# Query/key RMS-norm sums of squares moved to split F32R matmuls, with GpSimd producing the residual and two attention-plan slots shifted

A Trainium2 kernel in raw Bass, reviewed for correctness before it was run.

## The reference

~~~python
import math
import jax, jax.numpy as jnp
from jax import lax
import numpy as np
D_MODEL = 2048
BATCH = 1
SEQ = 256
DEPTH = 1
DEC_BATCH = 8
DEC_SEQ = 16
PAST_LEN = 256
CHUNK = 64
N_META = 16
H_ATT = 4
DQK_ATT = 128
DV_ATT = 256
H_M = 4
DQK_M = 128
DV_M = 256
D_FF = 4 * D_MODEL
N_BUCKETS = 32
MAX_DISTANCE = 128
Q_BLOCK = 128
M_BLOCK = 64
EPS = 1e-6
NEG = -1e30
ATT_QK = H_ATT * 2 * DQK_ATT
ATT_V = H_ATT * DV_ATT
M_QK = H_M * DQK_M
M_V = H_M * DV_M
N_IN = 2 * ATT_QK + ATT_V + 2 * M_QK + M_V + 2 * H_M + M_V
kernel_name = 'hymba_diffattn_mlstm_stream_step'
def rms_norm(x, g):
    xf = x.astype(jnp.float32)
    y = xf * lax.rsqrt(jnp.mean(xf * xf, axis=-1, keepdims=True) + EPS)
    return (y * g.astype(jnp.float32)).astype(x.dtype)
def rel_bucket(rel):
    nb = N_BUCKETS // 2
    max_exact = nb // 2
    ret = jnp.where(rel > 0, nb, 0)
    n = jnp.abs(rel)
    nf = jnp.maximum(n, 1).astype(jnp.float32)
    large = max_exact + (jnp.log(nf / max_exact) / math.log(MAX_DISTANCE / max_exact) * (nb - max_exact)).astype(jnp.int32)
    large = jnp.minimum(large, nb - 1)
    return ret + jnp.where(n < max_exact, n, large)
def split_in(z):
    sizes = (ATT_QK, ATT_QK, ATT_V, M_QK, M_QK, M_V, H_M, H_M, M_V)
    idx = [int(c) for c in np.cumsum(sizes)[:-1]]
    return jnp.split(z, idx, axis=-1)
def project(xn, w_in, b_i, b_f, q_norm_g, k_norm_g):
    B, T, _ = xn.shape
    f32 = jnp.float32
    aq, ak, av, mq, mk, mv, mi, mf, mo = split_in(xn @ w_in)
    aq = rms_norm(aq.reshape(B, T, H_ATT, 2, DQK_ATT), q_norm_g)
    ak = rms_norm(ak.reshape(B, T, H_ATT, 2, DQK_ATT), k_norm_g)
    av = av.reshape(B, T, H_ATT, DV_ATT)
    mq = mq.reshape(B, T, H_M, DQK_M).astype(f32)
    mk = mk.reshape(B, T, H_M, DQK_M).astype(f32) * (DQK_M ** -0.5)
    mv = mv.reshape(B, T, H_M, DV_M).astype(f32)
    ig = mi.astype(f32) + b_i.astype(f32)
    lf = jax.nn.log_sigmoid(mf.astype(f32) + b_f.astype(f32))
    og = jax.nn.sigmoid(mo).reshape(B, T, H_M, DV_M)
    return aq, ak, av, mq, mk, mv, ig, lf, og
def diff_lambda(lq1, lk1, lq2, lk2, lam_init):
    f32 = jnp.float32
    return (jnp.exp(jnp.sum(lq1.astype(f32) * lk1.astype(f32)))
            - jnp.exp(jnp.sum(lq2.astype(f32) * lk2.astype(f32))) + lam_init)
def diff_attn_block(q, k, v, qpos, qchunk, kpos, kchunk, rel_bias, lam, lam_init, subln_g):
    s = jnp.einsum('bqhcd,bkhcd->bchqk', q, k, preferred_element_type=jnp.float32) * (DQK_ATT ** -0.5)
    bias = jnp.transpose(rel_bias[rel_bucket(kpos[None, :] - qpos[:, None])], (2, 0, 1))
    s = s + bias.astype(jnp.float32)
    s = jnp.where(kchunk[None, :] <= qchunk[:, None], s, NEG)
    p = jax.nn.softmax(s, axis=-1)
    w = p[:, 0] - lam * p[:, 1]
    o = jnp.einsum('bhqk,bkhd->bqhd', w.astype(v.dtype), v)
    return rms_norm(o, subln_g) * (1.0 - lam_init)
def diff_attn_prompt(q, k, v, pos, chunk, rel_bias, lam, lam_init, subln_g):
    B, L = q.shape[:2]
    nqb = -(-L // Q_BLOCK)
    pad = nqb * Q_BLOCK - L
    qp = jnp.pad(q, ((0, 0), (0, pad), (0, 0), (0, 0), (0, 0)))
    qp = jnp.moveaxis(qp.reshape(B, nqb, Q_BLOCK, H_ATT, 2, DQK_ATT), 1, 0)
    posp = jnp.pad(pos, (0, pad), mode='edge').reshape(nqb, Q_BLOCK)
    chp = jnp.pad(chunk, (0, pad), mode='edge').reshape(nqb, Q_BLOCK)
    def one(args):
        qb, qpb, qcb = args
        return diff_attn_block(qb, k, v, qpb, qcb, pos, chunk, rel_bias, lam, lam_init, subln_g)
    out = lax.map(one, (qp, posp, chp))
    return jnp.moveaxis(out, 0, 1).reshape(B, nqb * Q_BLOCK, H_ATT, DV_ATT)[:, :L]
def mlstm_chunkwise(q, k, v, ig, lf, C0, n0, m0, blk):
    B, L = q.shape[:2]
    nb = L // blk
    def to_blocks(a):
        return jnp.moveaxis(a.reshape((B, nb, blk) + a.shape[2:]), 1, 0)
    xs = tuple(to_blocks(a) for a in (q, k, v, ig, lf))
    causal = jnp.tril(jnp.ones((blk, blk), dtype=bool))
    def step(carry, blkin):
        C, n, m = carry
        qb, kb, vb, ib, fb = blkin
        bh = jnp.moveaxis(jnp.cumsum(fb, axis=1), 1, 2)
        ih = jnp.moveaxis(ib, 1, 2)
        D = bh[:, :, :, None] - bh[:, :, None, :] + ih[:, :, None, :]
        D = jnp.where(causal, D, NEG)
        inter = bh + m[:, :, None]
        mt = jnp.maximum(inter, jnp.max(D, axis=-1))
        A = jnp.exp(D - mt[..., None]) * jnp.einsum('bthd,bshd->bhts', qb, kb)
        iw = jnp.exp(inter - mt)
        num = (jnp.einsum('bhts,bshe->bthe', A, vb)
               + jnp.moveaxis(iw, 1, 2)[..., None] * jnp.einsum('bhed,bthd->bthe', C, qb))
        den = jnp.sum(A, axis=-1) + iw * jnp.einsum('bhd,bthd->bht', n, qb)
        den = jnp.maximum(jnp.abs(den), jnp.exp(-mt))
        h = num / jnp.moveaxis(den, 1, 2)[..., None]
        bl = bh[:, :, -1]
        g = bl[:, :, None] - bh + ih
        m_new = jnp.maximum(bl + m, jnp.max(g, axis=-1))
        sw = jnp.exp(g - m_new[..., None])
        dec = jnp.exp(bl + m - m_new)
        C_new = dec[..., None, None] * C + jnp.einsum('bhs,bshe,bshd->bhed', sw, vb, kb)
        n_new = dec[..., None] * n + jnp.einsum('bhs,bshd->bhd', sw, kb)
        return (C_new, n_new, m_new), h
    (C, n, m), hs = lax.scan(step, (C0, n0, m0), xs)
    h = jnp.moveaxis(hs, 0, 1).reshape(B, L, H_M, DV_M)
    return h, C, n, m
def merge_and_ffn(x, att, hm, og, mnorm_g, w_out, norm2_g, w_up, w_down):
    B, T, _ = x.shape
    hm = rms_norm(hm, mnorm_g.reshape(H_M, DV_M)).astype(x.dtype) * og
    mix = jnp.concatenate([att.reshape(B, T, ATT_V), hm.reshape(B, T, M_V)], axis=-1)
    x = x + mix @ w_out
    u = jax.nn.relu(rms_norm(x, norm2_g) @ w_up)
    return x + jnp.square(u) @ w_down
def setup_inputs(seed: int = 0) -> dict:
    key = jax.random.key(seed)
    ks = jax.random.split(key, 32)
    f32 = jnp.float32
    def nrm(k, shape, s):
        return s * jax.random.normal(k, shape, f32)
    return {
        'x_prompt': nrm(ks[0], (BATCH, SEQ, D_MODEL), 1.0),
        'x_sample': nrm(ks[1], (DEC_BATCH, DEC_SEQ, D_MODEL), 1.0),
        'cache_k': nrm(ks[2], (DEPTH, DEC_BATCH, PAST_LEN, H_ATT, 2 * DQK_ATT), 1.0),
        'cache_v': nrm(ks[3], (DEPTH, DEC_BATCH, PAST_LEN, H_ATT, DV_ATT), 1.0),
        'state_C': nrm(ks[4], (DEPTH, DEC_BATCH, H_M, DV_M, DQK_M), 1.0),
        'state_n': nrm(ks[5], (DEPTH, DEC_BATCH, H_M, DQK_M), 1.0),
        'state_m': nrm(ks[6], (DEPTH, DEC_BATCH, H_M), 1.0),
        'meta_tokens': nrm(ks[7], (N_META, D_MODEL), 1.0),
        'rel_bias': nrm(ks[8], (N_BUCKETS, H_ATT), 0.5),
        'norm1_g': 1.0 + nrm(ks[9], (DEPTH, D_MODEL), 0.02),
        'w_in': nrm(ks[10], (DEPTH, D_MODEL, N_IN), D_MODEL ** -0.5),
        'b_i': nrm(ks[11], (DEPTH, H_M), 0.1),
        'b_f': 3.0 + nrm(ks[12], (DEPTH, H_M), 0.1),
        'q_norm_g': 1.0 + nrm(ks[13], (DEPTH, DQK_ATT), 0.02),
        'k_norm_g': 1.0 + nrm(ks[14], (DEPTH, DQK_ATT), 0.02),
        'lambda_q1': nrm(ks[15], (DEPTH, DQK_ATT), 0.1),
        'lambda_k1': nrm(ks[16], (DEPTH, DQK_ATT), 0.1),
        'lambda_q2': nrm(ks[17], (DEPTH, DQK_ATT), 0.1),
        'lambda_k2': nrm(ks[18], (DEPTH, DQK_ATT), 0.1),
        'subln_g': 1.0 + nrm(ks[19], (DEPTH, DV_ATT), 0.02),
        'mnorm_g': 1.0 + nrm(ks[20], (DEPTH, M_V), 0.02),
        'w_out': nrm(ks[21], (DEPTH, D_MODEL, D_MODEL), D_MODEL ** -0.5),
        'norm2_g': 1.0 + nrm(ks[22], (DEPTH, D_MODEL), 0.02),
        'w_up': nrm(ks[23], (DEPTH, D_MODEL, D_FF), D_MODEL ** -0.5),
        'w_down': nrm(ks[24], (DEPTH, D_FF, D_MODEL), D_FF ** -0.5),
    }
def reference(x_prompt, x_sample, cache_k, cache_v, state_C, state_n, state_m, meta_tokens, rel_bias,
              norm1_g, w_in, b_i, b_f, q_norm_g, k_norm_g, lambda_q1, lambda_k1, lambda_q2, lambda_k2,
              subln_g, mnorm_g, w_out, norm2_g, w_up, w_down):
    f32 = jnp.float32
    B, S, _ = x_prompt.shape
    Bd, Td, _ = x_sample.shape
    Pc = cache_k.shape[2]
    L = S + N_META
    Lp = -(-L // M_BLOCK) * M_BLOCK
    pad = Lp - L
    meta = jnp.broadcast_to(meta_tokens.astype(x_prompt.dtype)[None], (B, N_META, D_MODEL))
    xp = jnp.concatenate([meta, x_prompt], axis=1)
    xs = x_sample
    p_pos = jnp.arange(L, dtype=jnp.int32)
    p_chunk = jnp.where(p_pos < N_META, -1, (p_pos - N_META) // CHUNK)
    s_kpos = jnp.arange(Pc + Td, dtype=jnp.int32)
    s_qpos = s_kpos[Pc:]
    def padt(a, val):
        return jnp.pad(a, ((0, 0), (0, pad)) + ((0, 0),) * (a.ndim - 2), constant_values=val)
    kp, vp, Cp, np_, mp = [], [], [], [], []
    ksl, vsl, Csl, nsl, msl = [], [], [], [], []
    for l in range(DEPTH):
        lam_init = 0.8 - 0.6 * math.exp(-0.3 * l)
        lam = diff_lambda(lambda_q1[l], lambda_k1[l], lambda_q2[l], lambda_k2[l], lam_init)
        aq, ak, av, mq, mk, mv, ig, lf, og = project(rms_norm(xp, norm1_g[l]), w_in[l], b_i[l], b_f[l],
                                                     q_norm_g[l], k_norm_g[l])
        att = diff_attn_prompt(aq, ak, av, p_pos, p_chunk, rel_bias, lam, lam_init, subln_g[l])
        hm, C, n, m = mlstm_chunkwise(padt(mq, 0.0), padt(mk, 0.0), padt(mv, 0.0), padt(ig, NEG), padt(lf, 0.0),
                                      jnp.zeros((B, H_M, DV_M, DQK_M), f32), jnp.zeros((B, H_M, DQK_M), f32),
                                      jnp.zeros((B, H_M), f32), M_BLOCK)
        xp = merge_and_ffn(xp, att, hm[:, :L], og, mnorm_g[l], w_out[l], norm2_g[l], w_up[l], w_down[l])
        kp.append(ak.reshape(B, L, H_ATT, 2 * DQK_ATT))
        vp.append(av)
        Cp.append(C)
        np_.append(n)
        mp.append(m)
        aq, ak, av, mq, mk, mv, ig, lf, og = project(rms_norm(xs, norm1_g[l]), w_in[l], b_i[l], b_f[l],
                                                     q_norm_g[l], k_norm_g[l])
        k_new = ak.reshape(Bd, Td, H_ATT, 2 * DQK_ATT)
        k_all = jnp.concatenate([cache_k[l].astype(k_new.dtype), k_new], axis=1).reshape(Bd, Pc + Td, H_ATT, 2, DQK_ATT)
        v_all = jnp.concatenate([cache_v[l].astype(av.dtype), av], axis=1)
        att = diff_attn_block(aq, k_all, v_all, s_qpos, s_qpos // CHUNK, s_kpos, s_kpos // CHUNK,
                              rel_bias, lam, lam_init, subln_g[l])
        hm, C, n, m = mlstm_chunkwise(mq, mk, mv, ig, lf, state_C[l].astype(f32), state_n[l].astype(f32),
                                      state_m[l].astype(f32), Td)
        xs = merge_and_ffn(xs, att, hm, og, mnorm_g[l], w_out[l], norm2_g[l], w_up[l], w_down[l])
        ksl.append(k_new)
        vsl.append(av)
        Csl.append(C)
        nsl.append(n)
        msl.append(m)
    y_prompt = xp[:, N_META:]
    y_sample = xs
    return (y_prompt, y_sample,
            jnp.stack(kp), jnp.stack(vp), jnp.stack(Cp), jnp.stack(np_), jnp.stack(mp),
            jnp.stack(ksl), jnp.stack(vsl), jnp.stack(Csl), jnp.stack(nsl), jnp.stack(msl))
_drawn_inputs = setup_inputs
def setup_inputs(seed=0):
    import zlib
    import numpy as np
    out = dict(_drawn_inputs(seed))
    spreads = {}
    factors = {'q_norm_g': 4.987, 'k_norm_g': 2.852, 'subln_g': 5.732, 'mnorm_g': 8.0, 'norm2_g': 3.436}
    for name, (base, spread) in spreads.items():
        noise = np.random.default_rng([zlib.crc32(name.encode()), seed]).standard_normal(out[name].shape)
        drawn = base * np.exp(spread * noise) if base else spread * noise
        out[name] = __import__('jax').numpy.asarray(drawn.astype(out[name].dtype))
    for name, factor in factors.items():
        out[name] = (out[name] * factor).astype(out[name].dtype)
    return out
~~~

## The kernel before

This version passed the check below.

Parts that the change does not touch are left out, as marked.

~~~python
import math
from contextlib import ExitStack
import concourse.bass as bass
from concourse import mybir
P = 128
D = 2048
KT = D // P
SEQ, BD, TD, PAST, META = 256, 8, 16, 256, 16
CHUNK = 64
NH, DQ, DV = 4, 128, 256
DFF = 4 * D
NS = BD * TD
NPR = META + SEQ
TOK = NS + NPR
ROWS = (NS, P, P, NPR - 2 * P)
STARTS = (NPR, 0, P, 2 * P)
SAMPLE = slice(NPR, TOK)
LIVE = slice(META, TOK)
TAIL = ROWS[3]
KEYS = PAST + TD
ATTW = NH * 2 * DQ
N_MQ = 2 * ATTW + NH * DV
N_GATE = N_MQ + 2 * NH * DQ + NH * DV
N_MO = N_GATE + 2 * NH
EPS = 1e-6
NEG = -1e30
BUCKETS, MAXDIST = 32, 128
SPAN = 2 * NPR
RELMAX = NPR - 1
LAM_INIT = 0.8 - 0.6 * math.exp(0.0)
ATT_SCALE = DQ ** -0.5
QKEYS = (P + META, NPR)
F32 = mybir.dt.float32
F32R = mybir.dt.float32r
ALU = mybir.AluOpType
ACT = mybir.ActivationFunctionType
T_QK = 0
T_AV = 16
T_M = 24
T_HEADS = 42
T_OUT = 48
T_OUT2 = 56
T_MLP = 64
GROUPS = 4
PER_GROUP = 2 * KT
T_END = T_MLP + GROUPS * PER_GROUP
X_TURNED = (range(8, 12), range(12, 16), (), ())
X_AHEAD, X_LATER = range(0, 6), (range(6, 8), range(8, 12), range(12, 16), ())
X_HALF = (P - META) // 2
# ... lines 50 to 54 left out
        self.of[key] = (bank, n)
        self.count[bank] = n + 1
    def __getitem__(self, key):
        return self.of[key]
STEPS = [x for n in range(BD) for x in (n, ("p", n // 2, n % 2))]
def is_stream(step):
    return isinstance(step, int)
def keys_of(step):
    return KEYS if is_stream(step) else QKEYS[step[2]]
def w_parts(step):
    if is_stream(step):
        return [(0, P), (P, P), (None, P)]
    nk = keys_of(step)
    return [(at, min(P, nk - at)) for at in range(0, nk, P)]
FIRST_PAIR, PER_PAIR, TILE_LATER = 4, 8, 4
KEYS_AT = (-4, -2)
STEP_AT = (("scores", 0), ("exp", 0), ("weights", 0), ("turn", 3), ("out", 4), ("osum", 4), ("oroot", 5), ("oturn", 7))
OUT_STEPS = ("osum", "oroot", "oturn")
HEAD_AT = (("rows", 0), ("decay", 0), ("scores", 1), ("expo", 1), ("ksw", 1), ("states", 2), ("weigh", 3), ("cn", 4),
           ("take0", 4), ("take1", 5), ("take2", 5), ("take3", 6), ("num", 6), ("hsum", 6), ("cp", 7), ("og", 7),
           ("hroot", 8), ("hturn", 11), ("gate", 11))
EXPO_LATE, EXPO_TAIL = 3 * P, 5 * P
DVX = DV + 2
PER_HEAD = 13
FIRST_HEAD = 2
def in_order(steps):
    return sorted(steps, key=lambda s: s[0])
def gate_plan():
    plan = [(n, "gate", n) for n in range(18)]
    plan += [(4, "rb", 0), (9, "rb", 1)]
    plan += [(1, "lamp", 0), (3, "lam", 0)]
    return in_order(plan)
AV_AHEAD = T_M - T_AV - 2
def live_only(t):
    return t < 8 or T_M <= t < T_M + NH or T_M + 16 <= t < T_OUT
def att_plan():
    last = 4 * (T_HEADS - T_M) - 1
    plan = [(1, "mask", 0)]
    plan += [(4 * (j - AV_AHEAD), "av", j) for j in range(AV_AHEAD, 8)] + [(4 * j + 2, "ko", j) for j in range(8)]
    for n, step in enumerate(STEPS):
        s = FIRST_PAIR + PER_PAIR * (n // 2) + TILE_LATER * (n % 2)
        if is_stream(step):
            plan += [(s + KEYS_AT[0], "keys", (step, 0)), (s + KEYS_AT[1], "keys", (step, 1))]
        plan += [(min(s + at, last), what, n) for what, at in STEP_AT]
    return in_order(plan)
def head_plan():
    last = 4 * (T_OUT - T_HEADS - 1)
    plan = [(FIRST_HEAD - 1, "enter", 0), (last + 1, "att_mix", 0), (last + 2, "att_mix", 1)]
    for h in range(NH):
        s = FIRST_HEAD + PER_HEAD * h
        for what, at in HEAD_AT:
            plan.append((s + at, "take", (h, int(what[4:]))) if what.startswith("take") else (s + at, what, h))
        plan.append((max(s + 12, last + 5 + h), "mix", h))
    plan.append((FIRST_HEAD + PER_HEAD * (NH - 1) + 10, "nout", 0))
    return in_order(plan)
GATE_PLAN, ATT_PLAN, HEAD_PLAN = gate_plan(), att_plan(), head_plan()
Y_PLAN = [(r, c) for c in range(4) for r in range(3)]
Y_STARTS = (NPR, META, META + P)
Y_OUT = 2 * len(Y_PLAN)
Y_OUT_SUMMED = 2 * 2 * 4
LAST_IN_BANK = [("nout")] + [(x, *y, NH - 1) for x, y in (("num", (0,)), ("num", (1,)), ("num", (2,)), ("cp", ()),
                                                          ("hT", (0,)), ("hT", (1,)))]
class Side:
# ... lines 118 to 120 left out
    def __call__(self):
        self.slot += 1
        while self.due is not None and self.due <= self.slot:
            self.due = next(self.work, None)
    def finish(self):
# ... lines 126 to 190 left out
def build(nc, x_prompt, x_sample, cache_k, cache_v, state_C, state_n, state_m, meta_tokens, rel_bias, norm1_g,
# ... lines 192 to 194 left out
          k_sample, v_sample, C_sample, n_sample, m_sample):
    ctx = ExitStack()
    uses = plan_banks()
    with ctx:
        def sb(name, shape, dt=F32, scope=None):
            return (scope or ctx).enter_context(nc.sbuf_tensor(name, shape, dt))
        def sem(name):
            return ctx.enter_context(nc.semaphore(name))
        bias_rows = nc.dram_tensor("bias_rows", [NH, P, SPAN], F32).ap()
        mv_mo = nc.dram_tensor("mv_mo", [2 * 2 * NH, P, TOK], F32).ap()
        gate_rows = nc.dram_tensor("gate_rows", [3, NH, TOK], F32).ap()
# ... lines 206 to 209 left out
        a_lo = sb("a_lo", [P, KT, TOK], F32R)
        with ExitStack() as s:
            y_rows = sb("y_rows", [P, 3, D], scope=s)
        zt = sb("zt", [P, 16, TOK])
        z = zt[:].rearrange("p j t -> p (j t)")
        m1 = sb("m1", [P, 8, TOK])
        stage = sb("stage", [P, 4, TOK])
        with ExitStack() as s:
            gz = sb("gz", [P, 4 * NH * DV], scope=s)
        with ExitStack() as s:
            av_rows = sb("av_rows", [P, 4, NH * DV], scope=s)
        C_rows = sb("C_rows", [P, BD, 2, P])
        C_T = sb("C_T", [P, BD, DVX])
        gate8, fpre, ipre, lf, bcum, mrow, arow, crow, emrow, swrow = (
            gz[:, n * TOK:(n + 1) * TOK] for n in range(10))
        iwrow = gate8
        ident = sb("ident", [P, P])
        ones = sb("ones", [P, P])
        rstd_x = sb("rstd_x", [P, TOK])
        o_rows = sb("o_rows", [P, 2, DV])
        ocol = sb("ocol", [P, 2, 6])
        n_sq = sb("n_sq", [P, 2, TOK])
        n_y = sb("n_y", [P, 2, TOK])
        n_t = sb("n_t", [P, TOK])
        g1 = sb("g1", [P, KT])
        g1_rows = sb("g1_rows", [KT, P])
        g2 = sb("g2", [P, KT])
        g_q = sb("g_q", [P, 1])
        g_k = sb("g_k", [P, 1])
        g_sub = sb("g_sub", [P, 2])
        g_m = sb("g_m", [P, NH * 2])
        m0 = sb("m0", [NH, BD])
        m_out = sb("m_out", [NH, BD + 1])
        cols = sb("cols", [P, 2, 4, NH])
        emcol = sb("emcol", [P, 3, NH])
        hc = sb("hc", [P, 9, 3])
# ... lines 246 to 251 left out
        y_st = sb("y_st", [P, 7, 3])
        gate_b = sb("gate_b", [NH, 2])
        relb = sb("relb", [NH * BUCKETS, 1])
        with ExitStack() as s:
            xn = sb("xn", [P, 4, D], scope=s)
            diag = sb("diag", [P, 4, P], scope=s)
            gw_raw = sb("gw_raw", [P, KT * 8 + P], scope=s)
            gw_hi = sb("gw_hi", [P, KT * 8 + P], F32R, scope=s)
            gw_lo = sb("gw_lo", [P, KT * 8 + P], F32R, scope=s)
            rb_b = sb("rb_b", [NH * BUCKETS, P], scope=s)
            oh = sb("oh", [NH * BUCKETS, SPAN], scope=s)
            rb_rows = sb("rb_rows", [P, NH, SPAN], scope=s)
        with ExitStack() as s:
            kc = sb("kc", [P, 2, ATTW], scope=s)
            vc = sb("vc", [P, 2, 2, NH * DV], scope=s)
            kT = sb("kT", [P, 8, PAST], scope=s)
            s_sb = sb("s_sb", [P, 2, KEYS], scope=s)
            w_sb = sb("w_sb", [P, 2, KEYS], scope=s)
            w_new = sb("w_new", [P, 2, P], scope=s)
            wT = sb("wT", [P, 2, 3, P], scope=s)
            bias_s = sb("bias_s", [P, KEYS], scope=s)
            bias_p = sb("bias_p", [P, NH, sum(QKEYS)], scope=s)
            smx = sb("smx", [P, 4, 2], scope=s)
            ko = sb("ko", [P, 4, P], scope=s)
            amask = s_sb
        with ExitStack() as s:
            cB = sb("cB", [P, NH, TOK], scope=s)
            iwB = sb("iwB", [P, NH, NS], scope=s)
            mvo = sb("mvo", [P, 2, 4, TOK], scope=s)
            og_abs = sb("og_abs", [P, 2, TOK], scope=s)
            k_rows = sb("k_rows", [P, 4, P], scope=s)
# ... lines 283 to 298 left out
        acc = [ctx.enter_context(nc.psum_tensor(f"acc{i}", [P, 512], F32)) for i in range(2)]
        ssb = ctx.enter_context(nc.psum_tensor("ssb", [P, 512], F32))
        bank = [ctx.enter_context(nc.psum_tensor(f"bank{i}", [P, 512], F32)) for i in range(5)]
        bank.append(ssb)
        raw_landed = [sem(f"raw_landed{i}") for i in range(4)]
        hi_ready, lo_ready, w_used = sem("hi_ready"), sem("lo_ready"), sem("w_used")
        acc_free = sem("acc_free")
        full = [sem(f"bank_full{i}") for i in range(6)]
        free = [sem(f"bank_free{i}") for i in range(6)]
# ... lines 308 to 312 left out
        def fill(e, key):
# ... lines 314 to 316 left out
            return bank[b]
        def filled(ins, key):
            ins.then_inc(full[uses[key][0]], 1)
        def take(e, key):
# ... lines 321 to 325 left out
        def read_out(e, *keys):
            for key in keys:
                b, n = uses[key]
                e.wait_ge(free[b], n + 1)
        def done(e, *keys):
            for key in keys:
                b, n = uses[key]
# ... lines 333 to 358 left out
        def split_lo(e, pair, j, after=None):
            for q in range(4):
                slot = 2 * j + q // 2
                e.wait_ge(hi_ready, 8 * pair + 4 * j + q + 1)
                e.tensor_tensor(w_lo[:, q], raw[:, slot, 4 * (q % 2):4 * (q % 2) + 4, :],
                                w_hi[:, q].bitcast(F32), ALU.subtract).then_inc(lo_ready, 1)
                if after:
                    after(q)
        def mm_tile(e, pair, j, hi, lo, before=None, after=None, at=slice(0, TOK), used=None):
            for q in range(4):
                out = acc[j][:, at]
                if q == 0 and not (isinstance(pair, int) and pair == 0):
                    e.wait_ge(acc_free, (2 * pair + j if used is None else used) - 1)
                e.wait_ge(lo_ready, 8 * pair + 4 * j + q + 1)
                if before:
# ... lines 374 to 388 left out
        def mm_out(e, t, after=None):
            half, c = out_at(t)
            def free(k, r):
                if half == 0 and c == 0:
                    if r < 2:
                        e.wait_ge(acc_free, T_OUT - 1 + r)
                    else:
                        read_out(e, ("o", STEPS[-1]))
# ... lines 397 to 426 left out
        def x2_due(t, q):
            if t == T_MLP:
                return [(), (12, 13, 14, 15), (), ()][q]
            n = 4 * (t - T_OUT2 - 2) + q - 1
            return (4 * (n // 8) + n % 8,) if 0 <= n < 24 and n % 8 < 4 else ()
        def x2_bank(k):
            if k == KT - 1:
                return bank[1]
            return down_banks[k // 4 % 2][k % 4 % 3]
        def mm_down(e, g, c2, half, tail=False):
            def products(kq, q, r):
                k = 4 * kq + q
# ... lines 439 to 441 left out
                out, rows = down_banks[half][r][:], slice(Y_STARTS[r], Y_STARTS[r] + P)
                e.matmul(out, a_hi[:, k, rows], hi_w, start=k == 0, stop=False, skip_group_check=True)
                e.matmul(out, a_hi[:, k, rows], lo_w, start=False, stop=False, skip_group_check=True)
                last = e.matmul(out, a_lo[:, k, rows], hi_w, start=False, stop=k == KT - 1, skip_group_check=True)
                if k == KT - 1 and r < 2:
                    last.then_inc(S("y_summed"), 1)
                if r == 2:
                    last.then_inc(w_used, 1)
            for kq in range(4):
                pair, j = g * KT + 4 * c2 + (T_MLP // 2 + KT // 2 + 2 * half + kq // 2), kq % 2
                for qs in ((0, 1, 2, 3),) if tail and kq == 3 else ((0,), (1,), (2,), (3,)):
                    e.wait_ge(lo_ready, 8 * pair + 4 * j + qs[-1] + 1)
                    e.wait_ge(S("u_lo_made"), KT * g + (4 * kq + qs[-1] + 3))
# ... lines 455 to 459 left out
        n_mean, n_root = stage[:, 0:2], stage[:, 2:4]
        def pair_cols(u):
            return LIVE if u < 4 else slice(0, TOK)
        @block.gpsimd
        def _(e):
            def dma(out, in_, name):
                return e.dma_start(out, in_).then_inc(S(name), 16)
            e.memset(ident[:], 0.0).then_inc(S("consts"), 1)
            e.memset(ones[:], 1.0).then_inc(S("consts"), 1)
            e.wait_ge(S("consts"), 2)
            e.affine_select(out=ident[:], in_=ident[:], compare_op=ALU.not_equal, fill=1.0, base=0,
                            pattern=[[-1, P]], channel_multiplier=1).then_inc(S("consts"), 1)
            dma(xn[0:META, 1], meta_tokens, "x_small")
            dma(xn[0:TAIL, 3], x_prompt[0, 2 * P - META:SEQ], "x_small")
            e.memset(gw_raw[:, KT * 8:], 0.0).then_inc(S("gw_padded"), 1)
            e.wait_ge(S("x_in3"), 16 * 4)
            with nc.allow_non_contiguous_dma("small parameters, one element per partition"):
                dma(gw_raw[:, 0:KT * 8].rearrange("p (k n) -> p k n", n=8),
                    w_in[0, :, N_GATE:N_MO].rearrange("(k p) n -> p k n", p=P), "gw_in")
                dma(g2[:], norm2_g[0].rearrange("(k p) -> p k", p=P), "params")
                dma(g_q[:], q_norm_g.rearrange("o p -> p o"), "params")
                dma(g_k[:], k_norm_g.rearrange("o p -> p o"), "params")
                dma(g_sub[:], subln_g[0].rearrange("(k p) -> p k", p=P), "params")
                dma(g_m[:], mnorm_g[0].rearrange("(k p) -> p k", p=P), "params")
                for n, l in enumerate((lambda_q1, lambda_k1, lambda_q2, lambda_k2)):
                    dma(lamv[:, n:n + 1], l.rearrange("o p -> p o"), "params")
                for h in range(NH):
                    dma(relb[BUCKETS * h:BUCKETS * (h + 1)], rel_bias[:, h:h + 1], "params")
                dma(gate_b[:, 0:1], b_i.rearrange("o h -> h o"), "params")
                dma(gate_b[:, 1:2], b_f.rearrange("o h -> h o"), "params")
                dma(m0[:], state_m[0].rearrange("b h -> h b"), "params")
# ... lines 491 to 505 left out
                                                        ap=[[SPAN - 1, 32], [1, KEYS]]), "bias_in")
                for i in range(2):
                    dma(bias_p[:, h, i * QKEYS[0]:i * QKEYS[0] + QKEYS[i]],
                        bass.AP(tensor=bias_rows.tensor, offset=at - META - P * i,
                                ap=[[SPAN - 1, P], [1, QKEYS[i]]]), "bias_in")
            dma(amask[:], attn_mask.rearrange("i p k -> p i k"), "bias_in")
            for b in range(2):
                dma(vc[:, b], cache_v[0, b].rearrange("(a p) h n -> p a (h n)", p=P), f"vc_in{b}")
            e.wait_ge(S("rows_exp"), 3)
            dma(gate_rows[0], crow[0:NH], "rows_out")
            dma(gate_rows[2, :, 0:NS], iwrow[0:NH, 0:NS], "rows_out")
            e.wait_ge(S("m_out_made"), 2)
            with nc.allow_non_contiguous_dma("small"):
                dma(m_sample[0].rearrange("b h -> h b"), m_out[:, 0:BD], "m_stored")
                dma(m_prompt[0].rearrange("o h -> h o"), m_out[:, BD:BD + 1], "m_stored")
            read_out(e, *[("av", j) for j in range(8)])
            dma(v_sample[0].rearrange("b t h n -> (b t) (h n)"), av_rows[:, 0], "v_stored")
            vp = v_prompt[0, 0].rearrange("t h n -> t (h n)")
            dma(vp[0:2 * P].rearrange("(r p) n -> p r n", p=P), av_rows[:, 1:3], "v_stored")
            dma(vp[2 * P:NPR], av_rows[0:TAIL, 3], "v_stored")
            for b in range(1, BD):
                done(e, ("kT", b - 1, 3))
                dma(kc[:], cache_k[0, b].rearrange("(a p) h n -> p a (h n)", p=P), "kc_in")
                if b >= 2:
                    done(e, ("o", b - 2))
                    dma(vc[:, b % 2], cache_v[0, b].rearrange("(a p) h n -> p a (h n)", p=P), f"vc_in{b % 2}")
            e.wait_ge(S("w_made"), len(STEPS))
            e.wait_ge(S("ko_out"), 48 * 8)
            done(e, ("o", STEPS[-1]))
            e.wait_ge(S("v_stored"), 48)
            e.wait_ge(S("rows_out"), 32)
# ... lines 537 to 573 left out
            with e.Fori(0, GROUPS) as g:
                with e.Fori(0, KT // 2) as i:
                    for j in range(2):
                        e.wait_ge(S("u_hi_made"), KT * g + 2 * i + j + 1)
                        e.tensor_tensor(a_lo[:, bass.ds(2 * i + j, 1), LIVE], n_sq[:, j:j + 1, LIVE],
                                        a_hi[:, bass.ds(2 * i + j, 1), LIVE].bitcast(F32),
                                        ALU.subtract).then_inc(S("u_lo_made"), 1)
            for n, (r, c) in enumerate(Y_PLAN[:-3]):
                e.wait_ge(S("y_added"), Y_OUT + 12 * (GROUPS - 1) + n + 1)
# ... lines 583 to 591 left out
        def _(e):
# ... lines 593 to 603 left out
            def spill(tile):
                if T_M + 8 <= tile < T_OUT:
                    e.wait_ge(acc_free, tile + 1)
                    e.dma_start(mv_mo[tile - T_M - 8], stage[:, tile % 2]).then_inc(S(f"spilled{tile % 2}"), 16)
            def load_x(c):
# ... lines 609 to 638 left out
        def _(e):
# ... lines 640 to 654 left out
            def square_rows(r):
                e.activation(gz[0:ROWS[r], 0:D], xn[0:ROWS[r], r], ACT.Square,
                             accum_out=st4[0:ROWS[r], 0, r:r + 1]).then_inc(S("x_squared"), 1)
                e.wait_ge(S("x_squared"), r + 1)
# ... lines 659 to 675 left out
                        e.activation(crow[0:NH], lf[0:NH], ACT.Exp, scale=-1.0).then_inc(S("f_exp"), 1)
                        e.wait_ge(S("f_exp"), 1)
                        e.activation(arow[0:NH], crow[0:NH], ACT.Ln, bias=1.0).then_inc(S("f_ln"), 1)
                    elif (what, n) == ("gate", 13):
                        e.wait_ge(S("rows_ready"), 1)
                        e.activation(emrow[0:NH], mrow[0:NH], ACT.Exp, scale=-1.0).then_inc(S("rows_exp"), 1)
                        e.activation(swrow[0:NH], swrow[0:NH], ACT.Exp).then_inc(S("rows_exp"), 1)
                        e.activation(iwrow[0:NH, 0:NS], iwrow[0:NH, 0:NS], ACT.Exp).then_inc(S("rows_exp"), 1)
            side = Side(gate_work())
            for t in range(2, 8):
                split_hi(e, (t + 1) // 2, (t + 1) % 2, after=lambda q: side())
            side.finish()
            with e.Fori(4, T_AV // 2) as p:
                split_hi(e, p, 1)
                split_hi(e, p + 1, 0)
            def qk_norm(t, q):
                u = t - T_AV
                cols = pair_cols(u)
                if q == 0:
                    if u:
                        done(e, ("n", u - 1, 1))
                    e.activation(n_sq[:, :, cols], zt[:, 2 * u:2 * u + 2, cols], ACT.Square).then_inc(S("n_squared"), 1)
                elif q == 2:
                    read_out(e, ("n", u, 0), ("n", u, 1))
                    e.activation(n_root[:, :, cols], n_mean[:, :, cols], ACT.Ln).then_inc(S("n_logged"), 1)
                    e.wait_ge(S("n_logged"), u + 1)
                    if u:
                        e.wait_ge(S("n_done"), u)
                    e.activation(n_y[:, :, cols], n_root[:, :, cols], ACT.Exp, scale=-0.5).then_inc(S("n_rooted"), 1)
                    e.wait_ge(S("n_rooted"), u + 1)
                    e.activation(n_root[:, :, cols], n_y[:, :, cols], ACT.Square).then_inc(S("n_y2"), 1)
            for t in range(T_AV, T_M):
                split_hi(e, (t + 1) // 2, (t + 1) % 2, after=lambda q: qk_norm(t, q))
            def att_work():
                for slot, what, n in ATT_PLAN:
                    yield slot
                    step = STEPS[n] if what in ("exp", "turn", *OUT_STEPS) else None
                    if what == "ko":
                        b = take(e, ("ko", n))
                        if n == 0:
                            e.wait_ge(S("kc_in"), 16)
                        else:
                            e.wait_ge(S("ko_out"), 48 * n)
                        e.activation(ko[:, 0:3].rearrange("p r n -> p (r n)"), b[:, 0:3 * P], ACT.Copy)
                        taken(e.activation(ko[0:TAIL, 3], b[0:TAIL, 3 * P:4 * P], ACT.Copy), ("ko", n))
                        read_out(e, ("ko", n))
                        kp, cs = k_prompt[0, 0].rearrange("t h n -> t (h n)"), slice(n * P, (n + 1) * P)
                        e.dma_start(k_sample[0].rearrange("b t h n -> (b t) (h n)")[:, cs],
                                    ko[:, 0]).then_inc(S("ko_out"), 16)
                        e.dma_start(kp[0:2 * P, cs].rearrange("(r p) n -> p r n", p=P),
                                    ko[:, 1:3]).then_inc(S("ko_out"), 16)
                        e.dma_start(kp[2 * P:NPR, cs], ko[0:TAIL, 3]).then_inc(S("ko_out"), 16)
                    elif what == "keys":
                        i = 2 * n[1]
                        k = take(e, ("kT", n[0], i))
                        if n[0]:
                            done(e, ("s", n[0] - 1, 1))
                        taken(e.activation(kT[:, 2 * i:2 * i + 2].rearrange("p c k -> p (c k)"), k[:], ACT.Copy),
                              ("kT", n[0], i))
# ... lines 735 to 741 left out
                    elif what == "turn":
                        w = take(e, ("w", step))
                        if n >= 2:
                            done(e, ("o", STEPS[n - 2]))
                        parts = w_parts(step)
                        wide = [x for x in parts if x[1] == P]
# ... lines 748 to 787 left out
            def head_work():
                for slot, what, h in HEAD_PLAN:
# ... lines 790 to 851 left out
                    elif what == "att_mix":
                        e.wait_ge(w_used, 4 * (T_OUT - 1) + h + 1)
                        read_out(e, *[("oT", a) for a in STEPS])
                        for k in range(4 * h, 4 * h + 4):
                            e.activation(a_hi[:, k, LIVE], zt[:, k, LIVE], ACT.Copy).then_inc(S("mix_hi_made"), 1)
            side = Side(head_work())
            for t in range(T_HEADS, T_OUT2):
# ... lines 859 to 878 left out
            def first_up(q):
                new_x(T_MLP, q)
                if q == 3:
# ... lines 882 to 884 left out
                    e.activation(y_st[:, 4], y_st[:, 3], ACT.Exp, scale=-0.5).then_inc(S("y_rooted"), 1)
            def split_up(g, first=False):
                e.wait_ge(w_used, 4 * PER_GROUP * g + 4 * T_MLP)
                def pair(i, after):
                    for j in range(2):
                        split_hi(e, g * KT + i + (T_MLP // 2 + j), 1 - j, after=after if j == 0 else None)
                        e.wait_ge(S("u_made"), KT * g + 2 * i + j + 1)
                        at = bass.ds(2 * i + j, 1)
                        e.activation(a_hi[:, at, LIVE], n_sq[:, j:j + 1, LIVE], ACT.Copy).then_inc(S("u_hi_made"), 1)
                if first:
                    pair(0, first_up)
# ... lines 896 to 913 left out
        def _(e):
            tt, ts, stt = e.tensor_tensor, e.tensor_scalar, e.scalar_tensor_tensor
            e.memset(st4[:, 0], 1.0).then_inc(S("st_set"), 1)
            e.memset(zt[:, 0:8, 0:META], 0.0).then_inc(S("z_set"), 1)
            b = take(e, "g1")
            taken(e.tensor_copy(g1[:], b[:, 0:KT]), "g1")
# ... lines 920 to 944 left out
            e.wait_ge(S("gw_hi_made"), 1)
            tt(gw_lo[:], gw_raw[:], gw_hi[:].bitcast(F32), ALU.subtract).then_inc(S("gw_lo_made"), 1)
            b = take(e, "rstd")
            taken(e.tensor_copy(rstd_x[:], b[:, 0:TOK]), "rstd")
            read_out(e, "rstd")
            def scaled(p, j, out, scale=None, at=slice(0, TOK)):
# ... lines 951 to 954 left out
                else:
                    ins = stt(out[:, :, at], a, scale, r, ALU.mult, ALU.mult)
                ins.then_inc(acc_free, 1)
            scaled(0, 0, zt[:, 0:1], at=LIVE)
            split_lo(e, 1, 0)
# ... lines 960 to 1015 left out
            def gate_work():
                for slot, what, n in GATE_PLAN:
# ... lines 1018 to 1024 left out
                    elif what == "lam":
                        read_out(e, "lam")
                        stt(nlam[:], lame[:, 1:2], -LAM_INIT, lame[:, 0:1], ALU.add,
                            ALU.subtract).then_inc(S("lam_ready"), 1)
                    elif what == "rb":
                        for h in range(NH):
# ... lines 1031 to 1045 left out
            def qk_norm(t, q):
# ... lines 1047 to 1055 left out
                elif q == 3:
# ... lines 1057 to 1059 left out
                    e.wait_ge(S("n_nwt"), 2 * u + 1)
                    stt(n_y[:, :, cols], n_root[:, :, cols], 1.5, n_y[:, :, cols], ALU.add, ALU.mult).then_inc(S("n_nwt"), 1)
                    e.wait_ge(S("n_nwt"), 2 * u + 2)
                    pair = zt[:, 2 * u:2 * u + 2, cols]
                    stt(pair, pair, (g_q if u < 4 else g_k)[:, 0:1], n_y[:, :, cols], ALU.mult,
                        ALU.mult).then_inc(S("n_done"), 1)
            def take_av(n):
# ... lines 1067 to 1069 left out
                taken(e.tensor_copy(av_rows[0:TAIL, 3, cs], b[0:TAIL, 3 * P:4 * P]), ("av", n))
            e.wait_ge(acc_free, T_AV)
            e.wait_ge(S("rows_out"), 32)
            read_out(e, "gcols")
# ... lines 1074 to 1281 left out
            def head_work():
                for slot, what, h in HEAD_PLAN:
# ... lines 1284 to 1287 left out
                    elif what == "att_mix":
                        for k in range(4 * h, 4 * h + 4):
                            e.wait_ge(S("mix_hi_made"), k + 1)
                            tt(a_lo[:, k, LIVE], zt[:, k, LIVE], a_hi[:, k, LIVE].bitcast(F32),
                               ALU.subtract).then_inc(S("mix_lo_made"), 1)
                    elif what == "rows":
                        b = take(e, ("kn", h))
# ... lines 1295 to 1312 left out
                    elif what == "og":
                        e.wait_ge(S("og_step"), 3 * h + 3)
                        stt(vo[:, 2:4], vo[:, 2:4], 0.0, og_abs[:], ALU.min, ALU.subtract).then_inc(S("og_log"), 1)
                    elif what == "gate":
                        e.wait_ge(S("og_made"), h + 1)
# ... lines 1318 to 1322 left out
                    elif what == "mix":
                        read_out(e, ("hT", 0, h), ("hT", 1, h))
                        for x in range(2):
                            k = 8 + 2 * h + x
                            e.wait_ge(S("mix_hi_made"), k + 1)
                            tt(a_lo[:, k, LIVE], m1[:, h + 4 * x, LIVE], a_hi[:, k, LIVE].bitcast(F32),
                               ALU.subtract).then_inc(S("mix_lo_made"), 1)
                    elif what == "nout":
                        b = take(e, "nout")
# ... lines 1332 to 1335 left out
            def new_x(t, q):
                for k in x2_due(t, q):
                    e.wait_ge(S("x2_hi_made"), k + 1)
                    stt(x2g_lo[:, k, LIVE], x2_bank(k)[:, LIVE], g2[:, k:k + 1], x2g_hi[:, k, LIVE].bitcast(F32),
                        ALU.mult, ALU.subtract).then_inc(S("x2_lo_made"), 1)
            for t in range(T_OUT2, T_MLP):
                def after(q):
# ... lines 1343 to 1348 left out
            def first_up(q):
# ... lines 1350 to 1355 left out
                elif q == 3:
# ... lines 1357 to 1366 left out
                    e.wait_ge(S("rstd2_ready"), 1)
            def up(g, first=False):
                def pair(i, after):
                    for j in range(2):
                        t = KT * g + 2 * i + j
                        split_lo(e, g * KT + i + (T_MLP // 2 + j), 1 - j, after=after if j == 0 else None)
                        tile_done(e, g * KT + i + T_MLP // 2, j)
                        tt(n_t[:, LIVE], acc[j][:, LIVE], rstd_x[:, LIVE], ALU.mult).then_inc(acc_free, 1)
                        e.wait_ge(acc_free, KT * g + 2 * i + (T_OUT + j + 1))
                        e.wait_ge(S("u_lo_made"), t + 1)
                        stt(n_sq[:, j, LIVE], n_t[:, LIVE], 0.0, n_t[:, LIVE], ALU.max,
# ... lines 1378 to 1411 left out
        def _(e):
            def mm(out, lhsT, rhs, start, stop):
                return e.matmul(out, lhsT, rhs, start=start, stop=stop, skip_group_check=True)
            def turn(key, blocks):
# ... lines 1416 to 1439 left out
            for r in range(4):
                last = mm(b[:, STARTS[r]:STARTS[r] + ROWS[r]], ones[:], diag[:, r, 0:ROWS[r]], True, True)
            filled(last, "rstd")
            e.wait_ge(S("gw_lo_made"), 1)
            b = fill(e, "gates")
            for k in range(KT):
                mm(b[:, 0:TOK], gw_hi[:, 8 * k:8 * k + P], a_hi[:, k], k == 0, False)
                mm(b[:, 0:TOK], gw_hi[:, 8 * k:8 * k + P], a_lo[:, k], False, False)
                last = mm(b[:, 0:TOK], gw_lo[:, 8 * k:8 * k + P], a_hi[:, k], False, k == KT - 1)
            filled(last, "gates")
            def gate_work():
                for slot, what, n in GATE_PLAN:
                    yield slot
                    if what == "lam":
                        e.wait_ge(S("lam_prod"), 1)
                        b = fill(e, "lam")
                        filled(mm(b[:, 0:2], ones[:], lamp[:], True, True), "lam")
                    elif what == "rb":
                        e.wait_ge(S("rb_b_made"), 1)
                        for h in range(NH):
                            rows = slice(BUCKETS * h, BUCKETS * (h + 1))
                            b = fill(e, ("rb", h, n))
                            filled(mm(b[:, 0:NPR], rb_b[rows], oh[rows, NPR * n:NPR * (n + 1)], True, True), ("rb", h, n))
                    elif n == 17:
                        e.wait_ge(S("rows_exp"), 3)
# ... lines 1465 to 1467 left out
                        for a, row in enumerate((arow, swrow)):
                            for r in range(4):
                                last = e.transpose(b[0:ROWS[r], 4 * (4 * a + r):4 * (4 * a + r) + NH],
                                                   row[0:NH, STARTS[r]:STARTS[r] + ROWS[r]], ident[0:NH, 0:NH])
                        filled(last, "gcols")
            side = Side(gate_work())
            for t in range(2, 8):
                mm_tile(e, t // 2, t % 2, a_hi, a_lo, at=LIVE, after=lambda q: side())
            side.finish()
            with e.Fori(4, T_AV // 2) as p:
                for j in range(2):
                    mm_tile(e, p, j, a_hi, a_lo)
            def qk_sums(t, q):
                u = t - T_AV
                if q == 0 and u >= 2:
                    turn_av(u - 2)
                elif q == 1:
                    e.wait_ge(S("n_squared"), u + 1)
                    for x in range(2):
                        b = fill(e, ("n", u, x))
                        filled(mm(b[:, pair_cols(u)], ones[:], n_sq[:, x, pair_cols(u)], True, True), ("n", u, x))
            def turn_av(n):
                e.wait_ge(acc_free, T_AV + n + 1)
                turn_rows(("av", n), m1[:, n])
            def turn_rows(key, tile):
                b = fill(e, key)
                for at, src in row_blocks(tile):
                    last = e.transpose(b[0:src.shape[1], at:at + P], src, ident[:])
                filled(last, key)
            for t in range(T_AV, T_M):
                mm_tile(e, t // 2, t % 2, a_hi, a_lo, after=lambda q: qk_sums(t, q))
            def scores(n, b):
                if is_stream(b):
                    read_out(e, *[("kT", b, i) for i in range(4)])
                for c in range(2):
                    s_ = fill(e, ("s", b, c))
                    if is_stream(b):
                        q0 = NPR + b * TD
                        for h in range(NH):
                            hc = 2 * h + c
                            q = z[:, hc * TOK + q0:hc * TOK + q0 + 32]
                            out = s_[32 * h:32 * h + 32]
                            mm(out[:, 0:PAST], q, kT[:, hc], True, True)
                            last = mm(out[:, PAST:KEYS], q, zt[:, 8 + hc, q0:q0 + TD], True, True)
                    else:
                        _, h, i = b
                        hc, q0 = 2 * h + c, META + i * P
                        last = mm(s_[:, 0:QKEYS[i]], zt[:, hc, q0:q0 + P], zt[:, 8 + hc, 0:QKEYS[i]], True, True)
                    filled(last, ("s", b, c))
            def turn_weights(n, b):
                e.wait_ge(S("w_made"), n + 1)
                w = fill(e, ("w", b))
                for x, (at, width) in enumerate(w_parts(b)):
                    src = w_new[:, b % 2] if at is None else w_sb[:, n % 2, at:at + width]
                    last = e.transpose(w[0:width, x * P:(x + 1) * P], src, ident[:])
                filled(last, ("w", b))
            def out(n, b):
                o = fill(e, ("o", b))
# ... lines 1526 to 1615 left out
            def head_work():
                for slot, what, h in HEAD_PLAN:
                    yield slot
                    if what == "enter":
                        e.wait_ge(acc_free, T_M + 8)
                        e.wait_ge(S("ml_in"), 16 * 5)
                        turn("nT", [(0, n_in[:])])
# ... lines 1623 to 1722 left out
INS = ['x_prompt', 'x_sample', 'cache_k', 'cache_v', 'state_C', 'state_n', 'state_m', 'meta_tokens', 'rel_bias',
       'norm1_g', 'w_in', 'b_i', 'b_f', 'q_norm_g', 'k_norm_g', 'lambda_q1', 'lambda_k1', 'lambda_q2', 'lambda_k2',
       'subln_g', 'mnorm_g', 'w_out', 'norm2_g', 'w_up', 'w_down']
OUTS = [(1, SEQ, D), (BD, TD, D), (1, 1, NPR, NH, 2 * DQ), (1, 1, NPR, NH, DV), (1, 1, NH, DV, DQ),
        (1, 1, NH, DQ), (1, 1, NH), (1, BD, TD, NH, 2 * DQ), (1, BD, TD, NH, DV), (1, BD, NH, DV, DQ),
        (1, BD, NH, DQ), (1, BD, NH)]
def kernel(**inputs):
# ... lines 1730 to 1737 left out
    for name, a in given.items():
        arrays[f"in_{name}"] = a
        args.append(nc.dram_tensor(f"in_{name}", a.shape, mybir.dt.from_np(a.dtype), kind="ExternalInput").ap())
    for i, shape in enumerate(OUTS):
        args.append(nc.dram_tensor(f"out_{i}", shape, F32, kind="ExternalOutput").ap())
# ... lines 1743 to 1746 left out
~~~

## The change

The sums of squares behind the q/k head norms used a plain fp32 ones-matmul. They are now two F32R matmuls per tile: ScalarE squares straight into a rounded `n_hi`, GpSimd forms the fp32 square and the remainder `n_lo`, and TensorE accumulates both against `ones_r`. ScalarE squares one pair ahead, so TensorE should not wait for it. The new buffers borrow the space of `kT`, and the second key transposes and the key outputs move one slot later in the attention plan.

~~~diff
--- before.py
+++ after.py
@@ -66,9 +66,9 @@
         return [(0, P), (P, P), (None, P)]
     nk = keys_of(step)
     return [(at, min(P, nk - at)) for at in range(0, nk, P)]
 FIRST_PAIR, PER_PAIR, TILE_LATER = 4, 8, 4
-KEYS_AT = (-4, -2)
+KEYS_AT = (-4, -1)
 STEP_AT = (("scores", 0), ("exp", 0), ("weights", 0), ("turn", 3), ("out", 4), ("osum", 4), ("oroot", 5), ("oturn", 7))
 OUT_STEPS = ("osum", "oroot", "oturn")
 HEAD_AT = (("rows", 0), ("decay", 0), ("scores", 1), ("expo", 1), ("ksw", 1), ("states", 2), ("weigh", 3), ("cn", 4),
            ("take0", 4), ("take1", 5), ("take2", 5), ("take3", 6), ("num", 6), ("hsum", 6), ("cp", 7), ("og", 7),
@@ -89,9 +89,9 @@
     return t < 8 or T_M <= t < T_M + NH or T_M + 16 <= t < T_OUT
 def att_plan():
     last = 4 * (T_HEADS - T_M) - 1
     plan = [(1, "mask", 0)]
-    plan += [(4 * (j - AV_AHEAD), "av", j) for j in range(AV_AHEAD, 8)] + [(4 * j + 2, "ko", j) for j in range(8)]
+    plan += [(4 * (j - AV_AHEAD), "av", j) for j in range(AV_AHEAD, 8)] + [(4 * j + 3, "ko", j) for j in range(8)]
     for n, step in enumerate(STEPS):
         s = FIRST_PAIR + PER_PAIR * (n // 2) + TILE_LATER * (n % 2)
         if is_stream(step):
             plan += [(s + KEYS_AT[0], "keys", (step, 0)), (s + KEYS_AT[1], "keys", (step, 1))]
@@ -224,8 +224,9 @@
             gz[:, n * TOK:(n + 1) * TOK] for n in range(10))
         iwrow = gate8
         ident = sb("ident", [P, P])
         ones = sb("ones", [P, P])
+        ones_r = sb("ones_r", [P, P], F32R)
         rstd_x = sb("rstd_x", [P, TOK])
         o_rows = sb("o_rows", [P, 2, DV])
         ocol = sb("ocol", [P, 2, 6])
         n_sq = sb("n_sq", [P, 2, TOK])
@@ -263,8 +264,11 @@
             rb_rows = sb("rb_rows", [P, NH, SPAN], scope=s)
         with ExitStack() as s:
             kc = sb("kc", [P, 2, ATTW], scope=s)
             vc = sb("vc", [P, 2, 2, NH * DV], scope=s)
+            with ExitStack() as s_n:
+                n_hi = sb("n_hi", [P, 2, TOK], F32R, scope=s_n)
+                n_lo = sb("n_lo", [P, 2, TOK], F32R, scope=s_n)
             kT = sb("kT", [P, 8, PAST], scope=s)
             s_sb = sb("s_sb", [P, 2, KEYS], scope=s)
             w_sb = sb("w_sb", [P, 2, KEYS], scope=s)
             w_new = sb("w_new", [P, 2, P], scope=s)
@@ -471,8 +475,9 @@
                             pattern=[[-1, P]], channel_multiplier=1).then_inc(S("consts"), 1)
             dma(xn[0:META, 1], meta_tokens, "x_small")
             dma(xn[0:TAIL, 3], x_prompt[0, 2 * P - META:SEQ], "x_small")
             e.memset(gw_raw[:, KT * 8:], 0.0).then_inc(S("gw_padded"), 1)
+            e.tensor_copy(ones_r[:], ones[:]).then_inc(S("ones_r_made"), 1)
             e.wait_ge(S("x_in3"), 16 * 4)
             with nc.allow_non_contiguous_dma("small parameters, one element per partition"):
                 dma(gw_raw[:, 0:KT * 8].rearrange("p (k n) -> p k n", n=8),
                     w_in[0, :, N_GATE:N_MO].rearrange("(k p) n -> p k n", p=P), "gw_in")
@@ -517,8 +522,23 @@
             e.wait_ge(S("m_out_made"), 2)
             with nc.allow_non_contiguous_dma("small"):
                 dma(m_sample[0].rearrange("b h -> h b"), m_out[:, 0:BD], "m_stored")
                 dma(m_prompt[0].rearrange("o h -> h o"), m_out[:, BD:BD + 1], "m_stored")
+            for u in range(8):
+                cols = pair_cols(u)
+                e.wait_ge(acc_free, 2 * u + 2)
+                if u:
+                    e.wait_ge(S("n_low"), 2 * u)
+                for x in range(2):
+                    z2 = zt[:, 2 * u + x, cols]
+                    e.tensor_tensor(n_sq[:, x, cols], z2, z2, ALU.mult).then_inc(S("n_sq_made"), 1)
+                e.wait_ge(S("n_squared"), u + 1)
+                for x in range(2):
+                    e.wait_ge(S("n_sq_made"), 2 * u + x + 1)
+                    if u:
+                        done(e, ("n", u - 1, x))
+                    e.tensor_tensor(n_lo[:, x, cols], n_sq[:, x, cols], n_hi[:, x, cols].bitcast(F32),
+                                    ALU.subtract).then_inc(S("n_low"), 1)
             read_out(e, *[("av", j) for j in range(8)])
             dma(v_sample[0].rearrange("b t h n -> (b t) (h n)"), av_rows[:, 0], "v_stored")
             vp = v_prompt[0, 0].rearrange("t h n -> t (h n)")
             dma(vp[0:2 * P].rearrange("(r p) n -> p r n", p=P), av_rows[:, 1:3], "v_stored")
@@ -687,15 +707,17 @@
             side.finish()
             with e.Fori(4, T_AV // 2) as p:
                 split_hi(e, p, 1)
                 split_hi(e, p + 1, 0)
+            def n_square(u):
+                cols = pair_cols(u)
+                e.activation(n_hi[:, :, cols], zt[:, 2 * u:2 * u + 2, cols], ACT.Square).then_inc(S("n_squared"), 1)
             def qk_norm(t, q):
                 u = t - T_AV
                 cols = pair_cols(u)
-                if q == 0:
-                    if u:
-                        done(e, ("n", u - 1, 1))
-                    e.activation(n_sq[:, :, cols], zt[:, 2 * u:2 * u + 2, cols], ACT.Square).then_inc(S("n_squared"), 1)
+                if q == 3 and u + 1 < 8:
+                    done(e, ("n", u, 1))
+                    n_square(u + 1)
                 elif q == 2:
                     read_out(e, ("n", u, 0), ("n", u, 1))
                     e.activation(n_root[:, :, cols], n_mean[:, :, cols], ACT.Ln).then_inc(S("n_logged"), 1)
                     e.wait_ge(S("n_logged"), u + 1)
@@ -703,8 +725,9 @@
                         e.wait_ge(S("n_done"), u)
                     e.activation(n_y[:, :, cols], n_root[:, :, cols], ACT.Exp, scale=-0.5).then_inc(S("n_rooted"), 1)
                     e.wait_ge(S("n_rooted"), u + 1)
                     e.activation(n_root[:, :, cols], n_y[:, :, cols], ACT.Square).then_inc(S("n_y2"), 1)
+            n_square(0)
             for t in range(T_AV, T_M):
                 split_hi(e, (t + 1) // 2, (t + 1) % 2, after=lambda q: qk_norm(t, q))
             def att_work():
                 for slot, what, n in ATT_PLAN:
@@ -1481,12 +1504,13 @@
                 u = t - T_AV
                 if q == 0 and u >= 2:
                     turn_av(u - 2)
                 elif q == 1:
-                    e.wait_ge(S("n_squared"), u + 1)
                     for x in range(2):
+                        e.wait_ge(S("n_low"), 2 * u + x + 1)
                         b = fill(e, ("n", u, x))
-                        filled(mm(b[:, pair_cols(u)], ones[:], n_sq[:, x, pair_cols(u)], True, True), ("n", u, x))
+                        mm(b[:, pair_cols(u)], ones_r[:], n_hi[:, x, pair_cols(u)], True, False)
+                        filled(mm(b[:, pair_cols(u)], ones_r[:], n_lo[:, x, pair_cols(u)], False, True), ("n", u, x))
             def turn_av(n):
                 e.wait_ge(acc_free, T_AV + n + 1)
                 turn_rows(("av", n), m1[:, n])
             def turn_rows(key, tile):
~~~

## The check

The check is the build for the chip, then a run in the instruction-level simulator with its race detector on. The run must end, and the outputs must be finite and agree with the reference within bounds. The ways it can end:

A. it passes
B. a data race: two accesses to the same memory (SBUF, PSUM or DRAM) that nothing orders, a PSUM bank conflict among them
C. a semaphore race: a wait that different increments can meet, or an increment or clear that is not ordered with a wait and can change what the wait sees
D. deadlock or hang: instructions wait on each other for ever, whether the build finds the cycle, the simulator stops, or the run times out
E. NaN or inf turns up in an output or on the way
F. wrong values: finite, but they differ from the reference by more than the check allows
G. a read of memory that was never written or still holds another tile's data, or an access out of bounds
H. the build refuses the kernel: no space, an operand or instruction that the hardware rules do not allow, or a check of the builder such as low-precision accumulation
I. the chip stops the program with an error

## The review, before the run

**`n_hi`, ScalarE to GpSimd and TensorE.** `n_square(u)` increments `n_squared` once per u, eight in all. GpSimd waits `n_squared >= u + 1`. TensorE waits `n_low >= 2u + x + 1`, which implies it. Before rewriting, ScalarE runs `done(e, ("n", u, 1))`. That fill follows both `n_hi` matmuls and `n_low >= 2u + 2`, so GpSimd's reads are finished too. Safe.

**`n_lo`.** GpSimd waits `done(e, ("n", u - 1, x))` before rewriting half x, so the earlier matmul has read it. Safe.

**`n_sq`.** The write-to-read on GpSimd is held by `n_sq_made >= 2u + x + 1`. The rewrite is held by `n_low >= 2u`. This matters because GpSimd's cores are not ordered by program order (the Trainium skill, GPSIMD Engine Reference). GpSimd can write `n_sq` earlier than ScalarE did, but no visible code uses it before the q/k phase.

**`zt` inputs.** GpSimd waits `acc_free >= 2u + 2`, so tiles 2u and 2u+1 are written. For ScalarE, `n_square(0)` follows the split of tile 16. Assuming `split_hi` waits for slot reuse, TensorE has run tile 15 and seen `acc_free >= 14`. At the end of t = 16+u, tiles up to 14+u are known; 2u+3 is needed, and u <= 6. The in-place normalisation of a pair comes after its bank is filled, hence after GpSimd's reads.

**Aliased space.** After `kc` (8192 B) and `vc` (16384 B), `n_hi` and `n_lo` take 24576 to 30976 of the scope. `kT` takes 24576 to 32768, and `xn` row 3 lay there before. `xn` is finished in the first projection tiles, before the q/k phase. The first `kT` copy waits for a bank TensorE fills after the u = 7 sums, so all uses of `n_hi` and `n_lo` precede it. Later offsets inside the scope do not move.

**Progress.** TensorE at tile 16+u, q = 1 needs `n_low` for u. That needs `n_squared` u+1, issued at q = 3 of the previous trip or before the loop. GpSimd first passes `m_out_made >= 2`. The gate rows behind `m_out` lie in `gz`, which `av_rows` overwrites from t = 18, so this should be met before the phase. Its next wait, on the `av` banks, was already later than this loop.

**Plan shift.** `ko` and `keys(·,1)` go from slot 2 to slot 3 mod 4 and 8. At slot 11 the order becomes ko 2, oturn 0, turn 1, keys (1,1); the keys used to precede the two turns. Scores come at slot 12, still after the keys. ScalarE, VectorE and TensorE walk the same list. This holds if `plan_banks`, not shown, follows that list.

**`ones_r`.** The copy follows `consts >= 2`. Nothing shown waits on `ones_r_made`. TensorE is ordered only because `n_low` comes from later GpSimd instructions, which finish after the copy. The `ko` copies on ScalarE use the same idiom: only the second signals. This place deserves the least trust, should the detector treat GpSimd differently.

**Build.** F32R output from GpSimd `tensor_tensor` already exists for `a_lo`, and both matmul operands are F32R. Widths are 384 and 400, within one bank. `ones_r` costs 512 B per partition; visible allocations suggest it fits, narrowly. In the GpSimd block `cols` becomes a local name hiding the tensor `cols`; the visible GpSimd code never uses that tensor.

**PSUM and numerics.** `True, False` then `False, True` on the same columns of one bank is a proper accumulation. The ones are exact, and `n_lo` restores what rounding removed, including any ScalarE error in the square. For u < 4 only `LIVE` columns are written and read.

Chances: A 0.71, B 0.07, C 0.03, D 0.06, E 0.02, F 0.03, G 0.02, H 0.05, I 0.01.

Forecast: A

## The result

The version passed the check.

## An earlier try

An earlier version of this change failed with a data race:

~~~text
RaceCondition: Single-core race (core 0)
WRITE(n_sq) without proper synchronization with prior op READ(n_sq) which is Pool instruction #61, but this WRITE is only synchronized with Pool instructions through #60.
Prior Instruction I-144 :  PL TensorTensor wait:S[n_sq_made]>=1 out=[dt.float32r@n_lo_set+16:[[800, 128], [1, 384]]] in=[dt.float32@n_sq_set+16:[[800, 128], [1, 384]], dt.float32@n_hi_set+16:[[800, 128], [1, 384]]] op=AluOpType.subtract  update:S[n_low]++1
Current Instruction I-148 :  PL TensorTensor wait:S[acc_free]>=4 out=[dt.float32@n_sq_set+16:[[800, 128], [1, 384]]] in=[dt.float32@zt_set+816:[[6400, 128], [1, 384]], dt.float32@zt_set+816:[[6400, 128], [1, 384]]] op=AluOpType.mult  update:S[n_sq_made]++1
~~~

From that version to this one:

~~~diff
--- before.py
+++ after.py
@@ -520,18 +520,20 @@
             dma(gate_rows[0], crow[0:NH], "rows_out")
             dma(gate_rows[2, :, 0:NS], iwrow[0:NH, 0:NS], "rows_out")
             e.wait_ge(S("m_out_made"), 2)
             with nc.allow_non_contiguous_dma("small"):
                 dma(m_sample[0].rearrange("b h -> h b"), m_out[:, 0:BD], "m_stored")
                 dma(m_prompt[0].rearrange("o h -> h o"), m_out[:, BD:BD + 1], "m_stored")
             for u in range(8):
                 cols = pair_cols(u)
                 e.wait_ge(acc_free, 2 * u + 2)
+                if u:
+                    e.wait_ge(S("n_low"), 2 * u)
                 for x in range(2):
                     z2 = zt[:, 2 * u + x, cols]
                     e.tensor_tensor(n_sq[:, x, cols], z2, z2, ALU.mult).then_inc(S("n_sq_made"), 1)
                 e.wait_ge(S("n_squared"), u + 1)
                 for x in range(2):
                     e.wait_ge(S("n_sq_made"), 2 * u + x + 1)
                     if u:
                         done(e, ("n", u - 1, x))
                     e.tensor_tensor(n_lo[:, x, cols], n_sq[:, x, cols], n_hi[:, x, cols].bitcast(F32),
~~~

## Which parts matter

Each of these was run through the same check:

- the change without its part at lines 521 to 521 (from `read_out(e, *[("av", j) for j in range(8)])`) of the kernel before: deadlocked ("DeadlockException: Deadlock detected! / simulate(): machine quiescent with 22 timeline(s) still parked — deadlock: /   core 0 I-1000: parked on DeviceAcquire { device: Engine { engine: Activation, component: WAIT_STAGE }, role: OTHER, parts: DeviceParts { mask: 65535, mode: 0 } }")
- the change without its part at lines 707 to 1488 (from `for t in range(T_AV, T_M):`) of the kernel before: deadlocked ("DeadlockException: Deadlock detected! / simulate(): machine quiescent with 53 timeline(s) still parked — deadlock: /   core 0 I-1082: parked on SemWait { wait: SyncWait { sync_type: semaphore, id: 106, ant_name: Some("w_used"), wait_mode: sem_ge_imm, wait_value: Some(67), wait_reg: None }, receive_overhead_ns: 8 }")

## Why

**GpSimd rewriting `n_sq`.** The earlier try decides this place. Its race report names two Pool instructions.
- I-144 waits `n_sq_made>=1` and reads `n_sq`. It is the first subtraction of trip u = 0.
- I-148 waits `acc_free>=4`, so 2u + 2 = 4 and u = 1. It writes the same `n_sq` half.

The read was Pool instruction #61, and the write was synchronized only through #60. Both run on one engine in code order, and the detector did not accept that as ordering.

This version adds `e.wait_ge(S("n_low"), 2 * u)` before the squares. At u = 1 that asks for 2, which both subtractions of u = 0 supply. The wait cannot hang by itself, because those subtractions come earlier in the same engine's code. A wait for 2u - 1 would leave the second half's read uncovered at that wait (not run).

**The other waits in the GpSimd loop.** `e.wait_ge(S("n_sq_made"), 2 * u + x + 1)` puts each square before the subtraction that reads it. `done(e, ("n", u - 1, x))` keeps `n_lo` from being replaced before its matmul has read it. No run removed either wait alone.

**`n_hi`.** ScalarE calls `done(e, ("n", u, 1))` before `n_square(u + 1)`. That bank is filled only after TensorE has passed `n_low >= 2u + 2` and run both `n_hi` products. So one wait covers both readers, GpSimd and TensorE.

**GpSimd as a link in the chain.** TensorE now waits on `n_low`, which only the GpSimd loop raises. The run without that loop deadlocked. In code order, TensorE meets `n_low >= 1` after the second quarter (q == 1) of tile 16, and ScalarE's q == 2 read-out needs the bank TensorE would fill. The printed message names only an instruction that is waiting to get the Activation engine's wait stage, which agrees with ScalarE being stuck.

**Starting one pair ahead.** The square moved from q == 0 to q == 3 of the trip before, so the first square needs a call of its own, here `n_square(0)` before the loop. The second deadlocked run lacked that call and the new TensorE lines, but kept the q == 3 form. TensorE then waits `n_squared >= 1` after the second quarter (q == 1) of tile 16. The first square left is ScalarE's q == 3 step of the same trip, behind the splits for the earlier quarters.

The parked wait is `w_used` at 67 = 4 · 16 + 3, the third quarter of tile 16, which TensorE has not reached. Reading the waiter as ScalarE's split fits, but `split_hi` is left out. The run dropped both parts together, so it does not test the TensorE lines alone.

**Borrowed space.** `n_hi` and `n_lo` lie under `kT`. The first `kT` copy needs `take(e, ("kT", 0, 0))`, and TensorE fills that bank after its last sums, which already waited for the last `n_low`.

**Numbers.** `n_hi` and `n_lo` are added by `True, False` then `False, True` on one region, against exact ones. Dropping `n_lo` would leave only the rounded square; how large that error would be was not run.

**Not settled.** No run separates the two plan shifts, and `plan_banks` is left out. Nothing waits on `ones_r_made`; the pass shows that the detector found no race there, most likely because it takes later Pool increments as covering that copy. Nothing shown gives the speed gained.

## On a chip

TensorE reads `ones_r` with no wait on `ones_r_made`, so on a chip the copy must have landed by the time a later Pool instruction raises `n_low`. The Trainium skill, GPSIMD Engine Reference, says that each core starts an instruction after finishing its share of the one before, and that completion needs all eight cores; this supports the order, but no measurement shown covers this case. How exact F32R products are on the chip rests on nothing shown.

## The review in hindsight

The forecast was right, and the deciding step was "The rewrite is held by `n_low >= 2u`". The earlier try failed at exactly that rewrite when the wait was absent. The progress paragraph also holds: it named `n_squared` issued "at q = 3 of the previous trip or before the loop", and the run without the call before the loop, which also lacked the new TensorE lines, deadlocked.

One reason given was loose. The review tied the `n_sq` order to GpSimd's cores not being ordered by program order. That page speaks of reading partitions which a different core wrote, while here every operand sits on the same 128 partitions. What is shown to require the wait is the detector, which did not take program order on one engine as ordering; whether the chip needs it here is not shown.

The review gave least trust to `ones_r`, which passed. The nearest failure shown was `n_sq`, which the review had closed by its line.

## What to carry to other kernels

When work moves to another engine inside a loop, check the reuse of every scratch buffer across trips, reads before writes included, even if reader and writer are the same engine: the detector refused program order alone on Pool. When a producer is shifted one trip ahead, look for the call that primes the first trip and for the waits ahead of the shifted place. When a new engine joins a chain, check that it raises, on every trip, each count that its consumers expect from it.
